# A change to a kernel

A Trainium2 kernel in Tile for eight cores. Each change is traced through the code before it is run; then its result is given, and at the end why.

## The inputs

From the reference program:

~~~python
D_MODEL = 1024
BATCH = 1
SEQ = 512
DEPTH = 2
D_MIX = 1024
MLA_HEADS = 8
QK_NOPE = 64
QK_ROPE = 32
QK_HEAD = QK_NOPE + QK_ROPE
V_HEAD = 64
Q_LORA = 384
KV_LORA = 256
MLA_WIDTH = MLA_HEADS * V_HEAD
ROPE_THETA = 10000.0
Q_BLOCK = 128
POOL_WINDOWS = (2, 4, 8, 16)
POOL_GROUPS = len(POOL_WINDOWS)
POOL_WIDTH = D_MIX - MLA_WIDTH
POOL_GROUP_DIM = POOL_WIDTH // POOL_GROUPS
D_IN = Q_LORA + KV_LORA + QK_ROPE + POOL_WIDTH
D_FF = 2816
EPS = 1e-6
kernel_name = "hybrid_mla_pool_macaron_encoder"
_drawn_inputs = setup_float32
def setup_float32(seed: int = 0) -> dict:
    key = jax.random.key(0)
    ks = jax.random.split(key, 20)
    f32 = jnp.float32
    def w(k, shape, fan_in):
        return jax.random.normal(k, shape, f32) * (fan_in ** -0.5)
    def gain(k, shape):
        return 1.0 + 0.02 * jax.random.normal(k, shape, f32)
    return {
        "x": jax.random.normal(ks[0], (BATCH, SEQ, D_MODEL), f32),
        "ffn1_norm": gain(ks[1], (DEPTH, D_MODEL)),
        "ffn1_w_gu": w(ks[2], (DEPTH, D_MODEL, 2 * D_FF), D_MODEL),
        "ffn1_w_down": w(ks[3], (DEPTH, D_FF, D_MODEL), D_FF),
        "mix_norm": gain(ks[4], (DEPTH, D_MODEL)),
        "w_in": w(ks[5], (DEPTH, D_MODEL, D_IN), D_MODEL),
        "q_lat_norm": gain(ks[6], (DEPTH, Q_LORA)),
        "kv_lat_norm": gain(ks[7], (DEPTH, KV_LORA)),
        "w_uq": w(ks[8], (DEPTH, Q_LORA, MLA_HEADS * QK_HEAD), Q_LORA),
        "w_uk": w(ks[9], (DEPTH, KV_LORA, MLA_HEADS * QK_NOPE), KV_LORA),
        "w_uv": w(ks[10], (DEPTH, KV_LORA, MLA_HEADS * V_HEAD), KV_LORA),
        "q_norm": gain(ks[11], (DEPTH, QK_HEAD)),
        "k_norm": gain(ks[12], (DEPTH, QK_HEAD)),
        "w_pool": w(ks[13], (DEPTH, POOL_GROUPS, POOL_GROUP_DIM, POOL_GROUP_DIM), POOL_GROUP_DIM),
        "pool_scale": gain(ks[14], (DEPTH, POOL_WIDTH)),
        "w_out": w(ks[15], (DEPTH, D_MIX, D_MODEL), D_MIX),
        "ffn2_norm": gain(ks[16], (DEPTH, D_MODEL)),
        "ffn2_w_gu": w(ks[17], (DEPTH, D_MODEL, 2 * D_FF), D_MODEL),
        "ffn2_w_down": w(ks[18], (DEPTH, D_FF, D_MODEL), D_FF),
    }
def setup_float32(seed=0):
    import zlib
    import numpy as np
    out = dict(_drawn_inputs(seed))
    spreads = {}
    factors = {'ffn1_norm': 4.879,
     'mix_norm': 3.926,
     'q_lat_norm': 8.0,
     'kv_lat_norm': 8.0,
     'q_norm': 8.0,
     'k_norm': 8.0,
     'pool_scale': 4.023,
     'ffn2_norm': 6.246}
    for name, (base, spread) in spreads.items():
        noise = np.random.default_rng([zlib.crc32(name.encode()), seed]).standard_normal(out[name].shape)
        drawn = base * np.exp(spread * noise) if base else spread * noise
        out[name] = __import__('jax').numpy.asarray(drawn.astype(out[name].dtype))
    for name, factor in factors.items():
        out[name] = (out[name] * factor).astype(out[name].dtype)
    return out
def setup_inputs():
    return {k: jnp.asarray(v).astype(jnp.bfloat16) for k, v in setup_float32(0).items()}
~~~

## The kernel

This version passes the check below.

~~~python
import numpy as np
import ml_dtypes
import concourse.bass as bass
from concourse import mybir
ALL = ("core_a", "core_b", "hbm")
BF = mybir.dt.bfloat16
F32 = mybir.dt.float32
F16 = mybir.dt.float16
I32 = mybir.dt.int32
ACT = mybir.ActivationFunctionType
ALU = mybir.AluOpType
AX = mybir.AxisListType
GROUPS = [list(range(8))]
EPS = 1e-6
HID = 352
LAT = {"P": 0.2, "V": 0.13, "S": 0.2, "G": 0.15}
def input_shard_spec():
    return {
        "ffn1_w_down": (None, ALL, None),
        "ffn2_w_down": (None, ALL, None),
        "w_uq": (None, None, ALL),
        "w_uk": (None, None, ALL),
        "w_uv": (None, None, ALL),
        "w_pool": (None, ("core_a", "core_b"), None, "hbm"),
        "pool_scale": (None, ALL),
    }
def _rope_table():
    pos = np.arange(512, dtype=np.float32)
    inv = (10000.0 ** (-np.arange(0, 32, 2, dtype=np.float32) / 32)).astype(np.float32)
    ang = pos[:, None] * inv[None, :]
    c, s = np.cos(ang), np.sin(ang)
    tab = np.concatenate([c, c, -s, s], axis=1).astype(np.float32)
    return np.ascontiguousarray(tab.reshape(4, 128, 64).transpose(1, 0, 2))
def _band_table():
    out = np.zeros((8, 128, 5, 128), np.float32)
    for core in range(8):
        w = (2, 4, 8, 16)[core // 2]
        left, right = w // 2, w - 1 - w // 2
        full = np.zeros((512, 512), np.float32)
        for i in range(512):
            lo, hi = max(i - left, 0), min(i + right + 1, 512)
            full[lo:hi, i] = 1.0 / (hi - lo)
            full[i, i] -= 1.0
        blk = lambda a, b: full[a * 128 : a * 128 + 128, b * 128 : b * 128 + 128]
        out[core] = np.stack([blk(0, 0), blk(1, 1), blk(3, 3), blk(1, 0), blk(0, 1)], axis=1)
    return out.astype(ml_dtypes.bfloat16)
class Ev:
    def __init__(self):
        self.t = None
class Sched:
    def __init__(self):
        self.free = {"P": 0.0, "V": 0.0, "S": 0.0, "G": 0.0}
        self.threads = []
        self.n = 0
        self.prio = 0
    def spawn(self, gen, t, prio=None):
        ev = Ev()
        prio = self.prio if prio is None else prio
        self.n += 1
        self._next({"gen": gen, "prio": prio, "n": self.n, "ev": ev}, t, None)
        return ev
    def _next(self, th, t, eng):
        self.now = t + LAT.get(eng, 0.0)
        caller, self.prio = self.prio, th["prio"]
        now = self.now
        try:
            th["req"] = th["gen"].send(eng)
        except StopIteration:
            th["ev"].t = now
            return
        finally:
            self.prio, self.now = caller, now
        if isinstance(th["req"], tuple):
            th["req"], th["sp"] = {th["req"][0]: th["req"][1]}, th["req"][2] if len(th["req"]) > 2 else 0
        else:
            th["sp"] = th["req"].pop(None, 0) if isinstance(th["req"], dict) else 0
        same = eng == "P" and isinstance(th["req"], dict) and "P" in th["req"]
        th["t"] = t if same else self.now
        self.threads.append(th)
    def run(self):
        while self.threads:
            best = None
            for th in self.threads:
                r = th["req"]
                if isinstance(r, Ev):
                    if r.t is None:
                        continue
                    key = (max(th["t"], r.t), -1, 0, th["n"])
                    eng = None
                elif isinstance(r, float):
                    key, eng = (th["t"] + r, -1, 0, th["n"]), None
                else:
                    eng = min(r, key=lambda e: max(th["t"], self.free[e]) + r[e])
                    key = (max(th["t"], self.free[eng]), th["sp"], th["prio"], th["n"])
                if best is None or key < best[0]:
                    best = (key, th, eng)
            key, th, eng = best
            self.threads.remove(th)
            if eng is None:
                self._next(th, key[0], None)
            else:
                end = key[0] + th["req"][eng]
                self.free[eng] = end
                self._next(th, end, eng)
def kernel(tc, ins, outs):
    nc = tc.nc
    v, s, pe, sp = nc.vector, nc.scalar, nc.tensor, nc.sync
    out = outs[0]
    ident_d = nc.inline_tensor(np.eye(128).astype(ml_dtypes.bfloat16), name="ident_tab")
    rope_d = nc.inline_tensor(_rope_table(), name="rope_tab")
    band_d = nc.inline_tensor(_band_table(), name="band_tab")
    sc = Sched()
    with (
        tc.sbuf_pool(name="const", bufs=1) as cp,
        tc.sbuf_pool(name="wts", bufs=1) as wp,
        tc.sbuf_pool(name="act", bufs=2) as ap,
        tc.sbuf_pool(name="st", bufs=2) as stp,
        tc.psum_pool(name="ps", bufs=1) as pp,
    ):
        def bank(tag, dtype=F32, shape=None):
            return pp.tile(shape or [128, 512], dtype, tag=tag, bufs=1, name="bk" + tag)
        ident = cp.tile([128, 128], BF, name="ident")
        s.dma_start(out=ident[:], in_=ident_d[:, :])
        xrow = [ap.tile([128, 1024], BF, tag=f"fin{j}", bufs=1, name=f"xrow{j}") for j in range(4)]
        sp.dma_start(out=xrow[0][:], in_=ins["x"][0, 0:128, :])
        gsrc = cp.tile([48, 128], BF, name="gsrc")
        for n, key in enumerate(("ffn1_norm", "mix_norm", "ffn2_norm")):
            s.dma_start(
                out=gsrc[n * 16 : n * 16 + 16, :], in_=ins[key][:, :].rearrange("l (c d) -> (l c) d", c=8)
            )
        pid = nc.sync.partition_id()
        x0 = cp.tile([128, 4, 128], BF, name="x0")
        id16 = cp.tile([128, 128], F16, name="id16")
        id8 = cp.tile([128, 128], F16, name="id8")
        sel = cp.tile([128, 64], F16, name="sel")
        ones = cp.tile([128, 128], BF, name="ones")
        lones = cp.tile([128, 2], BF, name="lones")
        warm = cp.tile([128, 128], BF, name="warm")
        epsb = cp.tile([128, 1], F32, name="epsb")
        tabd = cp.tile([128, 2], F32, name="tabd")
        epsc = cp.tile([128, 2], F32, name="epsc")
        gains = cp.tile([128, 3, 2, 8], F32, name="gains")
        wgu = [wp.tile([128, 8, 2, 384], BF, name=f"wgu{i}") for i in range(3)]
        wdn = [wp.tile([128, 3, 1024], BF, name=f"wdn{i}") for i in range(3)]
        for w in wgu:
            nc.gpsimd.memset(w[:, :, :, HID:384], 0.0)
        def gu_dmas(f):
            l, key = f // 2, ("ffn1", "ffn2")[f % 2]
            o = []
            src = ins[key + "_w_gu"][l].rearrange("(c p) n -> p c n", p=128)
            for cc in range(4):
                for h in range(2):
                    o.append(
                        lambda cc=cc, h=h: sp.dma_start(
                            out=wgu[f % 3][:, cc * 2 : cc * 2 + 2, h, 0:HID],
                            in_=src[:, cc * 2 : cc * 2 + 2, bass.ds(pid * HID + h * 2816, HID)],
                        )
                    )
            return o
        def dn_dmas(f):
            l, key = f // 2, ("ffn1", "ffn2")[f % 2]
            dsrc = ins[key + "_w_down"][l]
            return [
                lambda t=t, k=k: sp.dma_start(out=wdn[f % 3][0:k, t, :], in_=dsrc[t * 128 : t * 128 + k, :])
                for t, k in ((0, 128), (1, 128), (2, 96))
            ]
        rope = cp.tile([128, 4, 64], F32, name="rope")
        band = cp.tile([128, 5, 128], BF, name="band")
        mixw = [{}, {}]
        win = wp.tile([128, 8, 1184], BF, name="win")
        def mix_dmas(l):
            m, o = mixw[l], []
            def tile(key, shape):
                m[key] = wp.tile(shape, BF, name=f"{key}_{l}")
                return m[key]
            def dma(dst, src, at=None):
                o.append((dst[0:1] if at is None else at, lambda: sp.dma_start(out=dst, in_=src)))
            wic = ins["w_in"][l].rearrange("(c p) n -> p c n", p=128)
            m["win"] = win
            uq, ukv = tile("uqb", [128, 3, 96]), tile("ukvb", [128, 2, 128])
            latg, qk = tile("latg", [128, 5]), tile("qkb", [128, 2, 96])
            pool, psb, wo = tile("pool", [128, 64]), tile("psb", [128, 1]), tile("out", [128, 1024])
            for c in range(8):
                dma(win[:, c, :], wic[:, c, :], win[0:1, c, 0:1])
            tp = lambda key: ins[key][l].rearrange("(t p) -> p t", p=128)
            wr = lambda key: ins[key][l].rearrange("(t p) n -> p t n", p=128)
            dma(uq[:], wr("w_uq"), uq[0:1, 0, 0:1])
            dma(ukv[:, :, 0:64], wr("w_uk"), ukv[0:1, 0, 0:1])
            dma(ukv[:, :, 64:128], wr("w_uv"), ukv[0:1, 0, 64:65])
            dma(latg[:, 0:3], tp("q_lat_norm"), latg[0:1, 0:1])
            dma(latg[:, 3:5], tp("kv_lat_norm"), latg[0:1, 3:4])
            dma(psb[64:128, :], ins["pool_scale"][l].unsqueeze(1), psb[64:65, :])
            dma(qk[:, 0, :], ins["q_norm"][l].partition_broadcast(128), qk[0:1, 0, 0:1])
            dma(qk[:, 1, :], ins["k_norm"][l].partition_broadcast(128), qk[0:1, 1, 0:1])
            if l == 0:
                dma(rope[:], rope_d[:, :, :], rope[0:1, 0, 0:1])
            if l == 0:
                dma(band[:], band_d[bass.ds(pid, 1), :, :, :].rearrange("o p b f -> (o p) b f"), band[0:1, 0, 0:1])
            dma(pool[:], ins["w_pool"][l, 0], pool[0:1, 0:1])
            dma(wo[0:64, :], ins["w_out"][l, bass.ds(pid * 64, 64), :], wo[0:1, 0:1])
            dma(wo[64:128, :], ins["w_out"][l, bass.ds(pid * 64 + 512, 64), :], wo[64:65, 0:1])
            big = [x for x in o if x[0].tensor.name == win.tensor.name]
            small = [x for x in o if x[0].tensor.name != win.tensor.name]
            n = len(big)
            return [[b] + small[i * len(small) // n : (i + 1) * len(small) // n] for i, b in enumerate(big)]
        def gate(*tiles):
            yield ("G", 0.1)
            for t in tiles:
                nc.gpsimd.memset(t, 0.0)
        def first_loads():
            for d in gu_dmas(0):
                d()
            sp.dma_start(out=xrow[1][:], in_=ins["x"][0, 128:256, :])
            for d in dn_dmas(0):
                d()
            for j in range(2, 4):
                sp.dma_start(out=xrow[j][:], in_=ins["x"][0, j * 128 : j * 128 + 128, :])
            for j in range(4):
                sp.dma_start(
                    out=x0[:, j, :],
                    in_=ins["x"][0, bass.ds(pid * 16 + 128 * j, 16), :].rearrange("r (c d) -> (r c) d", c=8),
                )
        first_loads()
        def loader():
            for t0, dt, groups in load_plan:
                if t0 > sc.now:
                    yield float(t0 - sc.now)
                for grp in groups:
                    if isinstance(grp, tuple):
                        grp[1].t = sc.now
                        continue
                    if isinstance(grp, Ev):
                        yield grp
                        continue
                    yield from gate(*[g[0] for g in grp])
                    for g in grp:
                        g[1]()
                    yield float(dt)
        def pairs(items, n):
            return [items[i : i + n] for i in range(0, len(items), n)]
        gud = lambda f: [(wgu[f % 3][0:1, cc * 2, h, 0:1], d) for (cc, h), d in zip(
            [(cc, h) for cc in range(4) for h in range(2)], gu_dmas(f))]
        dnd = lambda f: [(wdn[f % 3][0:1, t, 0:1], d) for t, d in enumerate(dn_dmas(f))]
        ffn0_done = Ev()
        pgo = [Ev(), Ev()]
        load_plan = [
            (8.0, 1.5, mix_dmas(0) + [("set", pgo[0])]),
            (26.0, 3.0, pairs(gud(1) + dnd(1), 2)),
            (48.0, 3.0, [ffn0_done] + pairs(gud(2) + dnd(2), 2)),
            (68.0, 2.5, mix_dmas(1) + [("set", pgo[1])]),
            (85.0, 4.0, pairs(gud(3) + dnd(3), 2)),
        ]
        def prep_mix(l):
            m = mixw[l]
            E = lambda dv, ds: {"V": dv, "S": ds}
            def ev(e, dst, src, scale=None):
                if e == "S":
                    s.activation(dst, src, ACT.Copy, scale=1.0 if scale is None else scale)
                elif scale is None:
                    v.tensor_copy(dst, src)
                else:
                    v.tensor_scalar(dst, src, scale, None, ALU.mult)
            lg = wp.tile([128, 5], F32, name=f"latgf{l}")
            ev((yield E(0.07, 0.2)), lg[:], m["latg"][:])
            m["uq"] = wp.tile([128, 3, 128], F16, name=f"wuq{l}")
            m["ukv"] = wp.tile([128, 2, 128], F16, name=f"wukv{l}")
            for t in range(3):
                ev((yield E(0.15, 0.2)), m["uq"][:, t, 0:96], m["uqb"][:, t, :], lg[:, t : t + 1])
            for t in range(2):
                ev((yield E(0.15, 0.2)), m["ukv"][:, t, :], m["ukvb"][:, t, :], lg[:, 3 + t : 4 + t])
            ev((yield E(0.1, 0.2)), m["uq"][:, :, 96:112], m["uq"][:, :, 80:96])
            ev((yield E(0.1, 0.2)), m["uq"][:, :, 112:128], m["uq"][:, :, 64:80])
            m["ps"] = wp.tile([128, 1], F32, name=f"pscale{l}")
            ev((yield E(0.07, 0.2)), m["ps"][64:128, :], m["psb"][64:128, :])
            g = wp.tile([128, 2, 96], F32, name=f"qkg{l}")
            ev((yield E(0.15, 0.2)), g[:, 0, :], m["qkb"][:, 0, :], 1.0 / 16)
            ev((yield E(0.15, 0.2)), g[:, 1, :], m["qkb"][:, 1, :], float(np.sqrt(96.0)))
            tab = wp.tile([128, 4, 256], F32, name=f"qktab{l}")
            for i, o_pe, o_n in ((0, 64, 0), (1, 128, 192)):
                bc = lambda a, b: g[:, i, a:b].unsqueeze(1).to_broadcast([128, 4, b - a])
                yield ("V", 0.35)
                v.tensor_copy(tab[:, :, o_n : o_n + 64], bc(0, 64))
                yield ("V", 0.25)
                v.tensor_tensor(tab[:, :, o_pe : o_pe + 32], rope[:, :, 0:32], bc(64, 96), ALU.mult)
                yield ("V", 0.15)
                v.tensor_tensor(tab[:, :, o_pe + 32 : o_pe + 48], rope[:, :, 32:48], bc(80, 96), ALU.mult)
                yield ("V", 0.15)
                v.tensor_tensor(tab[:, :, o_pe + 48 : o_pe + 64], rope[:, :, 48:64], bc(64, 80), ALU.mult)
            m["tab"] = tab
        def rsqrt(val, n, o):
            y = stp.tile([128, n], I32, tag=f"rs0_{n}", bufs=4, name="rs0")
            yield ("V", 0.08)
            v.tensor_scalar(y[:], val.bitcast(I32), -0.5, float(0x5F1FFFF9), ALU.mult, ALU.add)
            y = y[:].bitcast(F32)
            for it, (k0, k1) in enumerate(((-0.703952253, 0.703952253 * 2.38924456), (-0.5, 1.5))):
                a = stp.tile([128, n], F32, tag=f"rsa_{n}", bufs=4, name="rsa")
                b = stp.tile([128, n], F32, tag=f"rsb_{n}", bufs=4, name="rsb")
                y1 = stp.tile([128, n], F32, tag=f"rsy_{n}_{it}", bufs=4, name="rsy")
                yield ("V", 0.08)
                v.tensor_tensor(a[:], y, y, ALU.mult)
                yield ("V", 0.08)
                v.scalar_tensor_tensor(b[:], a[:], k0, val, ALU.mult, ALU.mult)
                yield ("V", 0.08)
                v.scalar_tensor_tensor(y1[:], b[:], k1, y, ALU.add, ALU.mult)
                y = y1[:]
            o[0] = y
        blocks = [
            [("aa", 0), ("pz", 0), ("la", 0)],
            [("ao", 0), ("xf", 1)],
            [("aa", 1), ("xf", 2), ("aa", 2), ("pz", 1), ("la", 1)],
            [("ao", 1), ("xf", 3)],
            [("aa", 3), ("fin", 0)],
        ]
        opened = {(k, j): Ev() for b in blocks for k in b for j in range(4)}
        cur = {"i": -1}
        def buffer(kind, j):
            if kind in ("aa", "ao"):
                return ap.tile([128, 8, 128], F16, tag="recv", bufs=8, name="recv")
            if kind == "xf":
                return ap.tile([128, 8, 128], F16, tag="xa", bufs=8, name="xa")
            if kind == "pz":
                return ap.tile([128, 8, 16], F16, tag=f"pz{j}", bufs=1, name="pz")
            if kind == "la":
                return ap.tile([128, 8, 96], F16, tag=f"la{j}", bufs=1, name="la")
            return ap.tile([128, 8, 128], BF, tag=f"fin{j}", bufs=1, name="fin")
        def open_block():
            cur["i"] += 1
            if cur["i"] == len(blocks):
                return
            keys = [(k, j) for k in blocks[cur["i"]] for j in range(4)]
            cur["buf"] = {key: buffer(key[0][0], key[1]) for key in keys}
            cur["cm"] = tc.collective(
                replica_groups=GROUPS, shared_outs=[b[:] for b in cur["buf"].values()], sems=len(keys)
            )
            cur["cc"] = cur["cm"].__enter__()
            cur["sem"] = dict(zip(keys, cur["cc"].sems))
            for key in keys:
                opened[key].t = sc.now
        def broadcast(key, src, out, **pat):
            yield opened[key]
            yield ("G", 0.1)
            dst = cur["buf"].pop(key)
            sem = cur["sem"][key]
            inc = cur["cc"].remote_dma_broadcast_einops(dst[:], src, remote_sem=sem, **pat)
            cur["cc"].wait_inc(sem, inc, acquire=[dst[:]])
            out.append(dst)
            if not cur["buf"]:
                cur["cm"].__exit__(None, None, None)
                open_block()
        def copy(e, dst, src, **kw):
            if e == "S":
                s.activation(dst, src, ACT.Copy, **kw)
            else:
                v.tensor_copy(dst, src)
        def eng(e):
            return v if e == "V" else nc.gpsimd
        def scaled(e, dst, src, scale):
            if e == "S":
                s.activation(dst, src, ACT.Copy, scale=scale)
            else:
                eng(e).tensor_scalar(dst, src, scale, None, ALU.mult)
        xT, xa = {}, {}
        tables = {}
        phases = {}
        for l in range(2):
            for kind in (1, 2):
                on = Ev()
                phases[("q", l, kind)] = {"on": on, "off": Ev(), "left": 6 if kind == 1 else 4}
            tables[l] = {"tanh": Ev(), "exp": Ev(), "nexp": 4, "nproj": 0, "exp_on": Ev(), "tanh_on": Ev()}
        def switch(after, func, ev):
            for e in after if isinstance(after, list) else [after]:
                yield e
            yield ("S", 1.35, -1)
            s.activation(tabd[:, 0:1], epsb[:], func)
            ev.t = sc.now
        def rnorm(j, kind, l, ps, o):
            if kind == 2 or (kind == 1 and j >= 2):
                ph = phases[("q", l, kind)]
                yield ph["on"]
                rt = stp.tile([128, 16], F32, tag="nrt", bufs=4, name="nrt")
                yield ("S", 0.2, -1)
                s.activation(rt[:], ps[:], ACT.Sqrt, scale=1.0 / 1024, bias=epsb[:])
                ph["left"] -= 1
                if ph["left"] == 0:
                    ph["off"].t = sc.now
                y = stp.tile([128, 16], F32, tag="nry", bufs=4, name="nry")
                yield ("V", 0.17, -2)
                v.reciprocal(y[:], rt[:])
                o[0] = y[:]
            else:
                val = stp.tile([128, 16], F32, tag="val", bufs=4, name="val")
                yield ("V", 0.08)
                v.tensor_scalar(val[:], ps[:], 1.0 / 1024, EPS, ALU.mult, ALU.add)
                yield from rsqrt(val[:], 16, o)
        def sumsq_rows(j, x, ps):
            sq = ap.tile([128, 8, 16], BF, tag=f"sq{j}", bufs=1, name="sq")
            yield ("S", 0.2, -2)
            s.activation(sq[:], x[:], ACT.Square)
            yield ("P", 0.2, -2)
            for c in range(8):
                pe.matmul(ps[:], lhsT=ones[:], rhs=sq[:, c, :], start=(c == 0), stop=(c == 7))
        def gain(kind, l):
            return gains[:, kind, l, :].unsqueeze(2).to_broadcast([128, 8, 16])
        def norm_gather(j, kind, l):
            x = xT[j]
            xg = ap.tile([128, 8, 16], F32, tag=f"xg{j}", bufs=1, name="xg")
            def gained():
                yield gready
                yield ("V", 0.2)
                v.tensor_tensor(xg[:], x[:], gain(kind, l), ALU.mult)
            eg = sc.spawn(gained(), sc.now - 0.15)
            ps = bank(f"a{j}", F32, [128, 16])
            yield from sumsq_rows(j, x, ps)
            o = [None]
            yield from rnorm(j, kind, l, ps, o)
            yield eg
            xn = ap.tile([128, 8, 16], F16, tag=f"xn{j}", bufs=2, name="xn")
            yield ("V", 0.2)
            v.tensor_tensor(xn[:], xg[:], o[0].unsqueeze(1).to_broadcast([128, 8, 16]), ALU.mult)
            o = []
            yield from broadcast(
                (("xf", 2 * l + kind // 2), j), xn[:].rearrange("p c r -> p (c r)"), o, repeat="R p f -> S p R f"
            )
            dst = o[0]
            xa[j] = lambda c: dst[:, :, c * 16 : c * 16 + 16]
            yield 1.7
        def first_norm(j):
            xr = xrow[j]
            junk = ap.tile([128, 1024], BF, tag=f"part{j}", bufs=1, name="xjunk")
            ss = stp.tile([128, 1], F32, tag="xss", bufs=4, name="xss")
            yield ("S", 1.0)
            s.activation(junk[:], xr[:], ACT.Square, accum_out=ss[:])
            val = stp.tile([128, 1], F32, tag="xval", bufs=4, name="xval")
            yield ("V", 0.08)
            v.tensor_scalar(val[:], ss[:], 1.0 / 1024, EPS, ALU.mult, ALU.add)
            o = [None]
            yield from rsqrt(val[:], 1, o)
            xs = ap.tile([128, 8, 128], F16, tag="recv", bufs=8, name="xs")
            yield ("V", 0.35)
            v.tensor_scalar(xs[:].rearrange("p c d -> p (c d)"), xr[:], o[0], None, ALU.mult)
            pta, ptb = bank(f"a{j}", F16, [128, 5, 128]), bank(f"b{j}", F16, [128, 3, 128])
            dst = ap.tile([128, 8, 128], F16, tag="xa", bufs=8, name="xa")
            g = gains[:, 0, 0, :]
            yield gready
            evs = []
            def ev_v():
                yield ("V", 0.76, -1)
                v.tensor_tensor(
                    dst[:, 0:5, :], pta[:], g[:, 0:5].unsqueeze(2).to_broadcast([128, 5, 128]), ALU.mult
                )
            def ev_s():
                for c in range(3):
                    yield ("S", 0.25, -1)
                    s.activation(dst[:, 5 + c, :], ptb[:, c, :], ACT.Copy, scale=g[:, 5 + c : 6 + c])
            for lo, hi, ps, ev in ((0, 5, pta, ev_v), (5, 8, ptb, ev_s)):
                yield ("P", 0.1 * (hi - lo), -1)
                for c in range(lo, hi):
                    pe.transpose(ps[:, c - lo, :], xs[:, c, :], id16[:])
                evs.append(sc.spawn(ev(), sc.now))
            for e in evs:
                yield e
            xa[j] = lambda c: dst[:, c, :]
        def load_xT(j):
            pt = bank(f"b{j}", BF, [128, 128])
            yield ("P", 0.1)
            pe.transpose(pt[:], x0[:, j, :], ident[:])
            t = ap.tile([128, 8, 16], F32, tag=f"xT{j}", bufs=2, name="xT")
            yield ("V", 0.2)
            v.tensor_copy(t[:], pt[:].rearrange("p (r c) -> p c r", c=8))
            xT[j] = t
        def evac_reduce(key, j, mm, dur, idm, pr, last=False, on_pe=True):
            part = ap.tile([128, 8, 8, 16], F16, tag=f"part{j}", bufs=1, name="part")
            evs = []
            def evac(ps, hf, eng):
                e = yield (eng or {"S": 0.48, "V": 0.6})
                src = ps[:].rearrange("p c (S r) -> p S c r", r=16)
                copy(e, part[:, :, hf * 4 : hf * 4 + 4, :], src)
            for hf in range(2):
                ps = bank(("a", "b")[hf] + str(j), F32, [128, 4, 128])
                yield ("P", dur * 4, pr)
                for c in range(4):
                    mm(ps[:, c, :], hf * 4 + c)
                evs.append(sc.spawn(evac(ps, hf, None), sc.now))
            yield evs[0]
            yield evs[1]
            if key[0] == "ao":
                done = tables[key[1]]
                done["nproj"] += 1
                if done["nproj"] >= 2 and done["nexp"] == 0 and done["exp"].t is None:
                    done["exp"].t = sc.now
            o = []
            yield from broadcast((key, j), part[:].rearrange("p S c r -> p S (c r)"), o, rearrange="R p S f -> S p R f")
            recv = o[0]
            arrive = sc.now + 1.85
            if j not in xT:
                yield from load_xT(j)
            yield float(max(0.0, arrive - sc.now))
            if on_pe:
                red = bank(f"a{j}", F32, [128, 128])
                yield ("P", 0.53, -1)
                for r in range(8):
                    pe.matmul(red[:], lhsT=idm[:], rhs=recv[:, r, :], start=(r == 0), stop=(r == 7))
            else:
                red = ap.tile([128, 128], F32, tag=f"red{j}", bufs=1, name="red")
                yield ("V", 1.14)
                v.tensor_reduce(red[:], recv[:].rearrange("p R f -> p f R"), AX.X, ALU.add)
            k = 8.0 if idm is id8 and not on_pe else 1.0
            yield ("V", 0.2, -2)
            rv = red[:].rearrange("p (c r) -> p c r", c=8)
            if last:
                xo = ap.tile([128, 16, 8], BF, tag=f"xo{j}", bufs=1, name="xo")
                v.scalar_tensor_tensor(xo[:].rearrange("p r c -> p c r"), rv, k, xT[j][:], ALU.mult, ALU.add)
                xT[j] = xo
                return
            xn = ap.tile([128, 8, 16], F32, tag=f"xT{j}", bufs=2, name="xT")
            v.scalar_tensor_tensor(xn[:], rv, k, xT[j][:], ALU.mult, ALU.add)
            xT[j] = xn
        def ffn(f, j, last=False):
            pr = 10 + 10 * f
            w, x = wgu[f % 3], xa[j]
            ba, bb = bank(f"a{j}", F32, [128, 2, 2, 128]), bank(f"b{j}", F32, [128, 2, 1, 128])
            th = ap.tile([128, 3, 128], F32, tag="th", bufs=2, name="th")
            sg = ap.tile([128, 3, 128], F32, tag="sg", bufs=3, name="sg")
            h = ap.tile([128, 3, 128], F16, tag=f"h{j}", bufs=1, name="h")
            def silu(t0, t1, ps):
                n = t1 - t0
                if f % 2 == 1:
                    yield tables[f // 2]["tanh_on"]
                yield ("S", 0.05 + 0.105 * n)
                s.activation(th[:, t0:t1], ps[:, 0], ACT.Tanh, scale=0.5)
                if f % 2 == 0 and j == 3 and t1 == 3:
                    tables[f // 2]["tanh"].t = sc.now
                yield ("V", 0.06 + 0.135 * n)
                v.scalar_tensor_tensor(sg[:, t0:t1], th[:, t0:t1], 1.0, ps[:, 0], ALU.add, ALU.mult)
                yield ("V", 0.06 + 0.135 * n)
                v.scalar_tensor_tensor(h[:, t0:t1], sg[:, t0:t1], 1.0 / 32, ps[:, 1], ALU.mult, ALU.mult)
            evs = []
            for t in range(3):
                for hh in range(2):
                    ps = ba[:, hh, t, :] if t < 2 else bb[:, hh, 0, :]
                    yield ("P", 0.53, pr)
                    for c in range(8):
                        pe.matmul(
                            ps,
                            lhsT=w[:, c, hh, t * 128 : t * 128 + 128],
                            rhs=x(c),
                            start=(c == 0),
                            stop=(c == 7),
                        )
                if t == 1:
                    evs.append(sc.spawn(silu(0, 2, ba), sc.now))
                if t == 2:
                    evs.append(sc.spawn(silu(2, 3, bb), sc.now))
            yield evs[0]
            yield evs[1]
            if f == 0 and j == 3:
                ffn0_done.t = sc.now
            def mm(ps, c):
                for t in range(3):
                    k = 128 if t < 2 else 96
                    pe.matmul(
                        ps,
                        lhsT=wdn[f % 3][0:k, t, c * 128 : c * 128 + 128],
                        rhs=h[0:k, t, :],
                        start=(t == 0),
                        stop=(t == 2),
                    )
            yield from evac_reduce(("aa", f), j, mm, 0.2, id8, pr - 5, last)
        heads = {
            "prow": wp.tile([128, 4, 128], F16, name="prow"),
            "qkT": wp.tile([128, 2, 4, 128], F16, name="qkT"),
            "vb": wp.tile([128, 4, 66], F16, name="vb"),
            "qk": wp.tile([128, 4, 2, 97], F16, name="qk"),
        }
        nc.gpsimd.memset(heads["qkT"][96:97, 1, :, :], -1.0)
        nc.gpsimd.memset(heads["vb"][:, :, 64:65], 1.0)
        mx = []
        for l in range(2):
            d = {"front": [Ev() for _ in range(4)], "prow_ev": [Ev() for _ in range(4)]}
            d["ay"] = [ap.tile([128, 128], F16, tag=f"ay{j}", bufs=2, name="ay") for j in range(4)]
            d.update(heads)
            mx.append(d)
        def pool(l, j):
            m, d = mixw[l], mx[l]
            prow, ay = d["prow"], d["ay"][j]
            for jj in range(max(0, j - 1), min(4, j + 2)):
                yield d["prow_ev"][jj]
            pm = bank(f"a{j}", F32, [128, 128])
            terms = [(j, 0 if j == 0 else (2 if j == 3 else 1))]
            if j < 3:
                terms.append((j + 1, 3))
            if j > 0:
                terms.append((j - 1, 4))
            yield ("P", 0.2, 3)
            for n, (jj, b) in enumerate(terms):
                pe.matmul(pm[:], lhsT=prow[:, jj, :], rhs=band[:, b, :], start=(n == 0), stop=(n == len(terms) - 1))
            mxd = ap.tile([128, 128], F16, tag="mxd", bufs=4, name="mxd")
            yield ("S", 0.16)
            s.activation(mxd[:], pm[:], ACT.Copy)
            py = bank(f"a{j}", F32, [128, 128])
            yield ("P", 0.07, 3)
            pe.matmul(py[64:128, :], lhsT=m["pool"][:], rhs=mxd[:], start=True, stop=True)
            yield ("S", 0.25)
            s.activation(ay[64:128, :], py[64:128, :], ACT.Copy, scale=m["ps"][64:128, :])
        def front(l, j):
            m, d, x = mixw[l], mx[l], xT[j]
            win = m["win"]
            lsq = ap.tile([128, 5, 128], BF, tag="lsq", bufs=2, name="lsq")
            lat = ap.tile([128, 6, 128], F16, tag="lat", bufs=2, name="lat")
            pr = 18 + 20 * l
            hi = -3 if j == 3 else -1
            rn = [None]
            pss = bank(f"a{j}", F32, [128, 16])
            def norm():
                yield from sumsq_rows(j, x, pss)
                yield from rnorm(j, 1, l, pss, rn)
            xg = ap.tile([128, 8, 16], F16, tag=f"xn{j}", bufs=2, name="xg16")
            e = yield ({"V": 0.2, "G": 0.7} if j < 3 else ("V", 0.2, -3))
            eng(e).tensor_tensor(xg[:], x[:], gain(1, l), ALU.mult)
            en = sc.spawn(norm(), sc.now - 0.33)
            def z(ps, n0):
                for c in range(8):
                    pe.matmul(ps, lhsT=win[:, c, n0 : n0 + 128], rhs=xg[:, c, :], start=(c == 0), stop=(c == 7))
            def prow():
                yield en
                za = bank(f"a{j}", F32, [128, 4, 16])
                for g in range(4):
                    yield ("P", 0.2, pr + 3)
                    z(za[:, g, :], 672 + 128 * g)
                zs = ap.tile([128, 4, 2, 16], F16, tag=f"zs{j}", bufs=1, name="zs")
                yield ("V", 0.2)
                v.tensor_tensor(
                    zs[:],
                    za[:].unsqueeze(2).to_broadcast([128, 4, 2, 16]),
                    rn[0].unsqueeze(1).unsqueeze(1).to_broadcast([128, 4, 2, 16]),
                    ALU.mult,
                )
                o = []
                yield from broadcast(
                    (("pz", l), j), zs[:].rearrange("p g h r -> p (g h) r"), o, rearrange="R p S f -> S p R f"
                )
                yield 1.2
                zr = bank(f"a{j}", F32, [128, 128])
                yield ("P", 0.07, 1)
                pe.matmul(zr[:], lhsT=o[0][:], rhs=id16[:], start=True, stop=True)
                yield ("S", 0.16)
                s.activation(d["prow"][:, j, :], zr[:], ACT.Copy)
                d["prow_ev"][j].t = sc.now
                if j == 3:
                    yield from pool(l, j)
            zb = bank(f"b{j}", F32, [128, 6, 16])
            for t in range(6):
                yield ("P", 0.2, pr - 3 if j < 3 else -1)
                z(zb[:, t, :], 128 * t if t < 5 else 544)
            lb = ap.tile([128, 6, 16], F16, tag=f"lb{j}", bufs=1, name="lb")
            yield en
            yield ("V", 0.17, -2)
            v.tensor_tensor(lb[:], zb[:], rn[0].unsqueeze(1).to_broadcast([128, 6, 16]), ALU.mult)
            ep = sc.spawn(prow(), sc.now)
            o = []
            yield from broadcast((("la", l), j), lb[:].rearrange("p t r -> p (t r)"), o, repeat="R p f -> S p R f")
            la = o[0]
            yield 1.7
            rows = lambda a, n: a[:, :, 0 : n * 16].rearrange("p R (t r) -> p t R r", t=n)
            yield prepped[l]
            def squares():
                e = yield ({"V": 0.41, "S": 0.62, "G": 1.7} if j < 3 else {"V": 0.41, "S": 0.62, None: hi})
                o = lsq[:].rearrange("p t (R r) -> p t R r", R=8)
                if e != "S":
                    eng(e).tensor_tensor(o, rows(la, 5), rows(la, 5), ALU.mult)
                else:
                    s.activation(o, rows(la, 5), ACT.Square)
            e = yield ({"V": 0.27, "G": 1.1} if j < 3 else ("V", 0.27, hi))
            eng(e).tensor_copy(lat[:].rearrange("p t (R r) -> p t R r", R=8), rows(la, 6))
            sqd = sc.spawn(squares(), sc.now - 0.4)
            ph = bank(f"b{j}", F32, [128, 322])
            yield ("P", 0.45, 1)
            for t in range(3):
                pe.matmul(ph[:, 0:128], lhsT=lat[:, t, :], rhs=m["uq"][:, t, :], start=(t == 0), stop=(t == 2))
            for t in range(2):
                pe.matmul(ph[:, 192:320], lhsT=lat[:, 3 + t, :], rhs=m["ukv"][:, t, :], start=(t == 0), stop=(t == 1))
            pe.matmul(ph[:, 128:192], lhsT=lat[:, 5, :], rhs=sel[:], start=True, stop=True)
            yield sqd
            yield ("P", 0.1, 1)
            for o, a, n in ((321, 0, 3), (320, 3, 2)):
                for t in range(n):
                    pe.matmul(
                        ph[:, o : o + 1],
                        lhsT=lsq[:, a + t, :],
                        rhs=lones[:, o - 320 : o - 319],
                        start=(t == 0),
                        stop=(t == n - 1),
                    )
            kv = ap.tile([128, 322], F32, tag="kv", bufs=4, name="kv")
            yield ("S", 0.33, hi)
            s.activation(kv[:], ph[:], ACT.Copy)
            ss = stp.tile([128, 4], F32, tag="ss", bufs=4, name="ss")
            tq = ap.tile([128, 256], F32, tag="tq", bufs=4, name="tq")
            def sumsq(col, lo, hi):
                junk = ap.tile([128, 96], BF, tag="junk", bufs=4, name="junk")
                yield ("S", 0.25, hi)
                s.activation(junk[:, 0 : hi - lo], kv[:, lo:hi], ACT.Square, accum_out=ss[:, col : col + 1])
            def gainrope():
                e = yield ("V", 0.34, hi)
                eng(e).tensor_tensor(tq[:], kv[:, 0:256], m["tab"][:, j, :], ALU.mult)
                pv = tq[:, 64:192].rearrange("p (a b) -> p a b", a=2)
                e = yield ("V", 0.14, hi)
                eng(e).tensor_tensor(pv[:, :, 0:32], pv[:, :, 0:32], pv[:, :, 32:64], ALU.add)
            eq = [sc.spawn(sumsq(*a), sc.now) for a in ((1, 128, 160), (2, 192, 256), (0, 0, 96))]
            val = stp.tile([128, 4], F32, tag="val3", bufs=4, name="val3")
            t1, t0 = val[:, 1:2], val[:, 3:4]
            tt = stp.tile([128, 1], F32, tag="tt", bufs=4, name="tt")
            yield ("V", 0.08, hi)
            v.tensor_tensor(val[:, 1:4:2], kv[:, 320:322], epsc[:], ALU.add)
            eg = sc.spawn(gainrope(), sc.now)
            for e in eq:
                yield e
            yield ("V", 0.08, hi)
            v.scalar_tensor_tensor(tt[:], ss[:, 1:2], t1, ss[:, 2:3], ALU.mult, ALU.add)
            yield ("V", 0.08, hi)
            v.scalar_tensor_tensor(val[:, 0:1], t0, EPS, ss[:, 0:1], ALU.mult, ALU.add)
            yield ("V", 0.08, hi)
            v.scalar_tensor_tensor(val[:, 2:3], t1, 96.0 * EPS, tt[:], ALU.mult, ALU.add)
            hq = phases[("q", l, 1)]
            yield hq["on"]
            rt = stp.tile([128, 3], F32, tag="hrt", bufs=4, name="hrt")
            yield ("S", 0.2, hi)
            s.activation(rt[:], val[:, 0:3], ACT.Sqrt)
            hq["left"] -= 1
            if hq["left"] == 0:
                hq["off"].t = sc.now
            r = stp.tile([128, 3], F32, tag="hry", bufs=4, name="hry")
            yield ("V", 0.08, hi)
            v.reciprocal(r[:], rt[:])
            qk = d["qk"]
            yield eg
            def kscale():
                e = yield ("V", 0.2, hi)
                eng(e).tensor_scalar(qk[:, j, 1, 64:96], tq[:, 128:160], rt[:, 1:2], r[:, 2:3], ALU.mult, ALU.mult)
            ek = sc.spawn(kscale(), sc.now)
            def vscale():
                e = yield {"S": 0.24, "V": 0.17, "G": 0.7, None: hi + 1}
                scaled(e, d["vb"][:, j, 0:64], kv[:, 256:320], r[:, 1:2])
            def qscale():
                yield ("V", 0.1, hi)
                v.tensor_scalar(qk[:, j, 0, 0:96], tq[:, 0:96], r[:, 0:1], None, ALU.mult)
            eqs = sc.spawn(qscale(), sc.now)
            e = yield {"S": 0.24, "V": 0.15, None: hi}
            scaled(e, qk[:, j, 1, 0:64], tq[:, 192:256], r[:, 2:3])
            evv = sc.spawn(vscale(), sc.now)
            yield ek
            yield eqs
            pt = bank(f"b{j}", F16, [96, 2, 128])
            yield ("P", 0.14, 1)
            for i in range(2):
                pe.transpose(pt[:, i, :], qk[:, j, i, 0:96], id16[:])
            e = yield {"S": 0.25, "V": 0.25, None: hi}
            copy(e, d["qkT"][0:96, :, j, :], pt[:])
            yield evv
            yield ep
        def attend(l, j):
            m, d = mixw[l], mx[l]
            qk, qkT, vb, prow = d["qk"], d["qkT"], d["vb"], d["prow"]
            qT, kT = qkT[:, 0, :, :], qkT[:, 1, :, :]
            ay = d["ay"][j]
            ps = bank(f"a{j}", F32, [128, 512])
            yield ("P", 0.27, 2)
            pe.matmul(ps[:], lhsT=qT[0:96, j, :], rhs=kT[0:96, :, :], start=True, stop=True)
            yield ("V", 0.6)
            v.tensor_reduce(qk[:, j, 0, 96:97], ps[:], AX.X, ALU.max)
            pt = bank(f"a{j}", F16, [97, 128])
            yield ("P", 0.07, 1)
            pe.transpose(pt[:], qk[:, j, 0, :], id16[:])
            yield ("V", 0.1)
            v.tensor_copy(qT[96:97, j, :], pt[96:97, :])
            st = bank(f"b{j}", F32, [128, 4, 128])
            yield ("P", 0.27, 1)
            for t in range(4):
                pe.matmul(st[:, t, :], lhsT=kT[0:97, t, :], rhs=qT[0:97, j, :], start=True, stop=True)
            tb = tables[l]
            yield tb["exp_on"]
            pT = ap.tile([128, 4, 128], F16, tag=f"pT{j}", bufs=1, name="pT")
            yield ("S", 0.48)
            s.activation(pT[:], st[:], ACT.Exp, scale=16.0)
            tb["nexp"] -= 1
            po = bank(f"a{j}", F32, [128, 65])
            yield ("P", 0.15, 1)
            for t in range(4):
                pe.matmul(po[:], lhsT=pT[:, t, :], rhs=vb[:, t, 0:65], start=(t == 0), stop=(t == 3))
            rc = stp.tile([128, 1], F32, tag="rc", bufs=4, name="rc")
            yield ("V", 0.07)
            v.reciprocal(rc[:], po[:, 64:65])
            av = ap.tile([128, 64], F16, tag="av", bufs=4, name="av")
            yield ("V", 0.12)
            v.tensor_scalar(av[:], po[:, 0:64], rc[:], None, ALU.mult)
            pa = bank(f"a{j}", F16, [64, 128])
            yield ("P", 0.07, 1)
            pe.transpose(pa[:], av[:], id16[:])
            yield ("V", 0.12)
            v.tensor_copy(ay[0:64, :], pa[:])
            def mm(dst, c):
                pe.matmul(dst, lhsT=m["out"][:, c * 128 : c * 128 + 128], rhs=ay[:], start=True, stop=True)
            yield from evac_reduce(("ao", l), j, mm, 0.07, id16, 4)
        gready = Ev()
        def consts():
            yield ("V", 0.1)
            v.memset(ones[:], 1.0)
            v.memset(warm[:], 1.0)
            v.memset(epsb[:], EPS)
            v.memset(lones[:, 0:1], 1.0 / 256)
            v.memset(lones[:, 1:2], 0.25)
            v.memset(epsc[:, 0:1], EPS)
            v.memset(epsc[:, 1:2], 96.0 * EPS)
            gps = bank("b0", BF, [128, 48])
            yield ("P", 0.1)
            pe.transpose(gps[:], gsrc[:], ident[0:48, 0:48])
            yield ("V", 0.1)
            v.tensor_copy(gains[:].rearrange("p a b c -> p (a b c)"), gps[:])
            gready.t = sc.now
            yield ("V", 0.2)
            v.tensor_copy(id16[:], ident[:])
            yield ("V", 0.2)
            v.tensor_scalar(id8[:], ident[:], 8.0, None, ALU.mult)
            yield ("V", 0.2)
            for o, a, n in ((0, 96, 32), (32, 112, 16), (48, 96, 16)):
                v.tensor_copy(sel[:, o : o + n], ident[:, a : a + n])
        def chunk(j):
            for l in range(2):
                if l == 0:
                    yield from first_norm(j)
                else:
                    yield from norm_gather(j, 0, l)
                stage[(2 * l, j)].t = sc.now
                yield from ffn(2 * l, j)
                yield from front(l, j)
                mx[l]["front"][j].t = sc.now
                if j < 3:
                    yield from pool(l, j)
                for e in mx[l]["front"]:
                    yield e
                yield from attend(l, j)
                stage[("x", l, j)].t = sc.now
                yield from norm_gather(j, 2, l)
                stage[(2 * l + 1, j)].t = sc.now
                yield from ffn(2 * l + 1, j, l == 1)
            xo = xT[j]
            pt = bank(f"a{j}", BF, [128, 128])
            yield ("P", 0.1)
            pe.transpose(pt[:], xo[:].rearrange("p r c -> p (r c)"), ident[:])
            xr = ap.tile([128, 128], BF, tag=f"xr{j}", bufs=1, name="xr")
            yield ("V", 0.12)
            v.tensor_copy(xr[:], pt[:])
            o = []
            yield from broadcast((("fin", 0), j), xr[:], o, repeat="R p f -> S p R f")
            fin = o[0]
            sp.dma_start(
                out=out[0, j * 128 : j * 128 + 128, :].rearrange("(R r) (c d) -> (r c) R d", r=16, c=8),
                in_=fin[:],
            )
        stage = {}
        for f in range(4):
            for j in range(4):
                stage[(f, j)] = Ev()
        for l in range(2):
            for j in range(4):
                stage[("x", l, j)] = Ev()
        def keep_warm(begin, end):
            if begin is not None:
                yield begin
            ps = bank("b0", F32, [128, 128])
            while end.t is None:
                yield ("P", 0.1, 99)
                if end.t is None:
                    pe.matmul(ps[:], lhsT=warm[:], rhs=warm[:], start=True, stop=True)
        def late(gen, t):
            yield t
            yield from gen
        ET = mybir.EngineType
        with tc.manual_schedule(engines={ET.PE, ET.Activation, ET.DVE, ET.Pool}):
            sc.spawn(consts(), 0.0, 0)
            prepped = [sc.spawn(late(prep_mix(l), pgo[l]), 0.0, 9) for l in range(2)]
            for j in range(4):
                sc.spawn(chunk(j), (0.3, 5.4, 8.6, 9.6)[j], j)
            for l in range(2):
                sc.spawn(keep_warm(stage[("x", l, 0)], stage[(2 * l + 1, 0)]), 0.0, 99)
            sc.spawn(loader(), 0.0, 9)
            for l in range(2):
                tb, q1, q2 = tables[l], phases[("q", l, 1)], phases[("q", l, 2)]
                sc.spawn(switch(tb["tanh"], ACT.Sqrt, q1["on"]), 0.0, 9)
                sc.spawn(switch(mx[l]["front"], ACT.Exp, tb["exp_on"]), 0.0, 9)
                sc.spawn(switch(tb["exp"], ACT.Sqrt, q2["on"]), 0.0, 9)
                sc.spawn(switch(q2["off"], ACT.Tanh, tb["tanh_on"]), 0.0, 9)
            sc.now = 0.0
            open_block()
            sc.run()
~~~

## The check

Each version is built for the chip and then run in the instruction-level simulator with its race detector on. The run must end, and the outputs must be finite and agree with the reference within bounds. A version can fail by a data race, a semaphore race, a deadlock, NaN or inf, wrong values, a read of memory that it has not written, or a refusal by the build. The simulator fills memory that was never written with NaN and refuses most reads of bytes that still belong to an earlier tile. Tile gives a tile its slot at its first write; tiles of one tag take their slots in the order in which the code first writes them, while other ready work may be reordered; a deadlock over slots is found when the kernel is built. The race detector takes semaphore waits and drains, with what follows from them, as order. Queue order serves between TensorE's matmuls and transposes, except in the row-tile case below; on another engine it does not order a compute instruction's write after an earlier compute instruction's read, whatever the distance. It also counts as data races, when nothing orders them, two engines on one PSUM bank and 32-partition quadrant, reads included; two matmuls from different row tiles of one tiling mode into one bank and quadrant; and two Pool instructions in which different Q7 cores both read or both write the same 16 partitions, the cores being counted from each operand's start partition. A wait on an engine's compute instruction covers its earlier compute instructions. Most reads of SBUF or PSUM bytes last written under another tensor's name are refused, padding included.

## Change 1, to the kernel above

~~~diff
--- before.py
+++ after.py
@@ -403,7 +403,7 @@
             return gains[:, kind, l, :].unsqueeze(2).to_broadcast([128, 8, 16])
         def norm_gather(j, kind, l):
             x = xT[j]
-            xg = ap.tile([128, 8, 16], F32, tag=f"xg{j}", bufs=1, name="xg")
+            xg = ap.tile([128, 8, 16], F32, tag="xg", bufs=3, name="xg")
             def gained():
                 yield gready
                 yield ("V", 0.2)
@@ -864,10 +864,10 @@
         for l in range(2):
             for j in range(4):
                 stage[("x", l, j)] = Ev()
-        def keep_warm(begin, end):
+        def keep_warm(begin, end, tag="b0"):
             if begin is not None:
                 yield begin
-            ps = bank("b0", F32, [128, 128])
+            ps = bank(tag, F32, [128, 128])
             while end.t is None:
                 yield ("P", 0.1, 99)
                 if end.t is None:
@@ -881,6 +881,7 @@
             prepped = [sc.spawn(late(prep_mix(l), pgo[l]), 0.0, 9) for l in range(2)]
             for j in range(4):
                 sc.spawn(chunk(j), (0.3, 5.4, 8.6, 9.6)[j], j)
+            sc.spawn(keep_warm(gready, stage[(0, 0)], "b3"), 0.0, 99)
             for l in range(2):
                 sc.spawn(keep_warm(stage[("x", l, 0)], stage[(2 * l + 1, 0)]), 0.0, 99)
             sc.spawn(loader(), 0.0, 9)
~~~

### Trace

1. The diff, hunk by hunk.
 - `norm_gather`: the `xg` tile ([128, 8, 16] F32, 512 bytes per partition) moves from four tags of one slot to one tag `"xg"` with `bufs=3`.
 - `keep_warm` gains `tag="b0"`, passed to `bank`.
 - A third `keep_warm` is spawned from `gready` to `stage[(0, 0)]`, writing PSUM bank `b3`.

2. Accesses of `xg`. The only writer is `gained()`: `v.tensor_tensor(xg[:], x[:], gain(kind, l), ALU.mult)`. The only reader is the `xn` multiply, also on DVE. The `xg` in `front` uses tag `xn{j}`, so it is outside this pool. SBUF falls from four slots to three.

3. Do four live tiles deadlock? DVE's order is the emission order of `Sched`. A fourth first write emitted ahead of the first tile's `xn` multiply would wait for a read behind it on the same queue. The test is whether three `xg` writes, and not four, precede the first `xn`, in each of three rounds: (kind 0, l=1), (kind 2, l=0), (kind 2, l=1). Layer 0 starts through `first_norm`, which has no `xg`.

4. Kind 0, l=1. Chunks arrive out of `ffn(1, j)`, which costs PE 6×0.53 + 8×0.2 + 0.53 = 5.3 us per chunk, so arrivals are microseconds apart. From `xg` to `xn` there is one square, eight matmuls and either `rsqrt` or the reciprocal. For kind 0 `rnorm` takes the `rsqrt` branch with no phase wait: about 0.4+0.4+0.2+7×0.21, near 2.5 us. Four overlapping tiles would need a spread below that, against roughly 16 us. Closed.

5. Kind 2 is the tight round, because every chunk waits for all `front` events and `rnorm` waits on `ph["on"]`. Set time 0 at the last front. The score matmuls end at 0.27, 0.54, 0.81, 1.08. The 0.6 us maxima on DVE, interleaved with the small copies, end near 1.07, 1.67, 2.37, 3.07. Exps start near 2.37, 3.07, 3.77, 4.25. The output projections are evacuated near 6.1, 6.9, 7.6 and 8.8.

6. The second evacuation, at 6.9, finds `nexp == 0` and sets `tb["exp"]`. The Sqrt switch takes ScalarE from about 7.1 to 8.5, so `on` is near 8.7. Does that hold back chunk 0? Chunk 0 broadcasts, waits 1.85, reduces (0.53) and adds, reaching `norm_gather` near 9.2, after `on`. The phase wait costs it nothing.

7. `xg` writes then fall near 9.1 (chunk 0), 9.9 (chunk 1), 10.7 (chunk 2) and 11.9 (chunk 3). Chunk 0's Sqrt starts near 10.0, its reciprocal near 10.4 and its `xn` near 10.7. Three tiles are live at most; the fourth write trails the first `xn` by about 1.1 us. On a tie, chunk 0 has the lower `prio`. Layer 1 repeats this pattern; `prep_mix(1)` has priority 9 and would have to move chunks by more than a microsecond relative to each other. The margin is estimated, not exact.

8. Is slot reuse itself ordered? The fourth write reuses a slot whose reader is an earlier DVE instruction. The Trainium skill's VectorE page says a DRAIN does not make same-engine dependence safe, so a wait is needed; Tile generates it from the tile release. Since the read is ahead in the queue, that wait can be met.

9. New `keep_warm` on `b3`. `gready` is set near 0.8, after `v.memset(warm[:], 1.0)` is emitted, so `warm` has a writer. It is BF on both operands, with a [128, 128] F32 output of 512 bytes in a 2 KiB bank.

10. Could its tile in `b3` still be written once another `b3` tile opens? The next is `ptb` in `first_norm(3)`, which starts at 9.6 and transposes only after square, `rsqrt` and scaling, past 12. `stage[(0, 0)]` is set after chunk 0's first norm: 0.3, square to 1.5, `rsqrt` to 3.2, scaling to 3.7, transposes and evacuation to about 7. The loop rechecks `end.t is None` and stops well before. Each matmul has `start=True, stop=True`, and nobody reads it. `ptb`'s transposes follow on TensorE in issue order, which the skill's PSUM page states for its writes.

11. Does the loop end? Each trip adds 0.1 us to PE time, and chunk 0's requests become the smaller key, so `end` is reached after roughly 55 matmuls. Chunk 0 is delayed by at most about 0.1 us, small against step 7's margin. The two older `keep_warm` calls keep `b0`.

12. Values are unchanged: the same multiply feeds `xn`, and warm matmuls are never consumed. The riskiest new access is chunk 3's kind 2 `xg` write, closed by chunk 0's `xn` multiply being emitted first. The forecast is a pass, with a slot deadlock the remaining risk.

Verdict before the run: it passes the check (chance of passing: 87 in 100).

### Result

The version passed the check.

## Why change 1 passed

A near version deadlocked:

~~~text
concourse.bass_interp.DeadlockException: Deadlock detected!
Tile bkb0_278 (needed by I-290, InstMatmult from kernel.py::458) is waiting for a slot of tag 'b0' of pool 'ps' (bufs=1); all of that tag's slots are held by bkb0_228.
If the tiles on a line above must be live at the same time, raise bufs= for their tag or give some of them another tag.
Core 0, ins I-291, InstMatmult from kernel.py::458 deadlocked waiting for instruction I-290, InstMatmult from kernel.py::458 to start in instruction I-291
Core 0, ins I-292, InstMatmult from kernel.py::458 deadlocked waiting for instruction I-291, InstMatmult from kernel.py::458 to start in instruction I-292
[cut]
~~~

From that version to this one:

~~~diff
--- before.py
+++ after.py
@@ -404,5 +404,5 @@
         def norm_gather(j, kind, l):
             x = xT[j]
-            xg = ap.tile([128, 8, 16], F32, tag=f"xg{j}", bufs=1, name="xg")
+            xg = ap.tile([128, 8, 16], F32, tag="xg", bufs=3, name="xg")
             def gained():
                 yield gready
@@ -865,8 +865,8 @@
             for j in range(4):
                 stage[("x", l, j)] = Ev()
-        def keep_warm(begin, end):
+        def keep_warm(begin, end, tag="b0"):
             if begin is not None:
                 yield begin
-            ps = bank("b0", F32, [128, 128])
+            ps = bank(tag, F32, [128, 128])
             while end.t is None:
                 yield ("P", 0.1, 99)
@@ -882,5 +882,5 @@
             for j in range(4):
                 sc.spawn(chunk(j), (0.3, 5.4, 8.6, 9.6)[j], j)
-            sc.spawn(keep_warm(gready, stage[(0, 0)]), 0.0, 99)
+            sc.spawn(keep_warm(gready, stage[(0, 0)], "b3"), 0.0, 99)
             for l in range(2):
                 sc.spawn(keep_warm(stage[("x", l, 0)], stage[(2 * l + 1, 0)]), 0.0, 99)
~~~

`keep_warm` takes one PSUM tile and writes it until `end.t` is set, so no other tile of that tag may be first written in between. The third call runs from `gready` to `stage[(0, 0)]`, which is set only after `first_norm(0)`. Inside that window `first_norm(0)` transposes into `ptb`, tag `b0`, and then waits for `ev_v` and `ev_s` while warm matmuls go on.

The near version put the warm tile on `b0`. The message shows this: `bkb0_278`, needed by I-290 at `kernel.py::458`, waits for the slot held by `bkb0_228`. Counted from the hunk header, 458 is `pe.transpose(ps[:, c - lo, :], xs[:, c, :], id16[:])`; the three stuck ids I-290 to I-292 fit the three transposes into `ptb`. `bkb0_228` is the warm tile: the only earlier `b0` tile, `gps`, is read for the last time before `gready` is set. Its release needs warm matmuls that stand behind the transposes in the TensorE order.

Passing `"b3"` removes the cycle: chunk 3 starts at 9.6 and first uses `b3` past 12, while the warm loop ends near 7. The older calls may stay on `b0`, because between their events chunk 0 runs only `norm_gather(0, 2, l)`, which uses `a0`. The `xg` tag holds if three tiles suffice in emission order, which the build confirms. The rule comes from the code (`bufs=1`, TensorE order kept by `manual_schedule`) and the message.

On a chip. No chip run of this version is shown, and a pass in the simulator leaves that open.

The trace in hindsight. The forecast was right. Step 10 decided it: it set the first use of `b3` against the end of the warm loop. It did not say why `b0` would break, though step 11's remark on the older calls left that open too. Step 4's "7×0.21" is false: `val` plus the seven operations of `rsqrt` make eight, so about 2.7 us; the conclusion stands. Step 2's "outside this pool" is false: the `xg` in `front` comes from the same pool `ap` and is only outside the tag, which is enough for the slot count. Step 8's "does not make same-engine dependence safe" is false: the VectorE page speaks of a read-after-write, and this slot reuse is a write after a read. Steps 5 to 7 rested on estimated times; the result settles that the three `xg` slots cause no deadlock.

To carry over. When a filler loop holds a `bufs=1` PSUM tile until an event, check every first write of that tag that is emitted before the event, including those in the very stage that sets it.
